# A change to a kernel

A Trainium2 kernel in raw Bass. Each change is traced through the code before it is run; then its result is given, and at the end why.

## The inputs

From the reference program:

~~~python
D_MODEL = 1024
BATCH = 1
SEQ = 256
DEPTH = 2
CHUNK = 64
N_A_LAYERS = DEPTH // 2
N_B_LAYERS = DEPTH - N_A_LAYERS
MLA_HEADS = 8
Q_LORA = 384
KV_LORA = 256
NOPE_DIM = 128
ROPE_DIM = 64
V_DIM = 128
ROPE_THETA = 10000.0
Q_BLOCK = 128
B_HEADS = 16
B_HEAD_DIM = 64
LEFT_CHUNKS = 8
BAND = (LEFT_CHUNKS + 1) * CHUNK
MAX_REL = 256
REL_TABLE = MAX_REL + CHUNK
D_FF = -(-8 * D_MODEL // (3 * 256)) * 256
EPS = 1e-6
DEPTH_2 = 1
HEAD_DIM = 64
N_HEADS_MOBA = 8
N_HEADS_SB = 8
MOBA_WIDTH = N_HEADS_MOBA * HEAD_DIM
SB_WIDTH = N_HEADS_SB * HEAD_DIM
N_BRANCHES = 2
IN_WIDTH = 3 * MOBA_WIDTH + 3 * SB_WIDTH + N_BRANCHES * D_MODEL
MOBA_BLOCK = 256
MOBA_TOPK = 3
MOBA_Q_CHUNK = 16
SB_Q_BLOCK = 128
D_FF_2 = 2816
CONV_WIDTH = 3
REL_BUCKETS = 32
REL_MAX_DIST = 128
NORM_EPS = 1e-6
NEG_INF = -1e30
_drawn_inputs = setup_inputs
def setup_inputs(seed=0):
    out = dict(first_inputs(seed))
    for name, value in second_inputs(seed + 1).items():
        if name != "x":
            out[name + "_2"] = value
    return out
def setup_inputs(seed=0):
    import zlib
    import numpy as np
    out = dict(_drawn_inputs(seed))
    spreads = {}
    factors = {'b_ada_2': 3.148, 'g_mix_2': 5.045, 'rel_bias_2': 3.852, 'g_ffn_2': 2.79, 'b_conv_2': 8.0}
    for name, (base, spread) in spreads.items():
        noise = np.random.default_rng([zlib.crc32(name.encode()), seed]).standard_normal(out[name].shape)
        drawn = base * np.exp(spread * noise) if base else spread * noise
        out[name] = __import__('jax').numpy.asarray(drawn.astype(out[name].dtype))
    for name, factor in factors.items():
        out[name] = (out[name] * factor).astype(out[name].dtype)
    return out
~~~

## The kernel

This version passes the check below. Parts that the changes do not touch are left out, as marked.

~~~python
import itertools
from contextlib import ExitStack
import numpy as np
import concourse.bass as bass
from concourse import mybir
F32 = mybir.dt.float32
F32R = mybir.dt.float32r
I32 = mybir.dt.int32
ALU = mybir.AluOpType
ACT = mybir.ActivationFunctionType
T = 256
P = 128
# ... lines 13 to 15 left out
PIECE = 16
# ... lines 17 to 34 left out
STREAM = [("wa", 56), ("wuk", 16), ("wuv", 16), ("wuq", 36), ("wo0", 64), ("gu0", 352), ("dn0", 176),
          ("wkv_v", 64), ("wkv_k", 64), ("wq1", 64), ("wo1", 64), ("gu1", 352), ("dn1", 176),
          ("win_v", 64), ("win_k", 64), ("win_q", 64), ("win_g", 128), ("wbr", 64), ("wout", 64),
          ("up2", 704 // 2), ("dn2", 176)]
FINE = ("wa", "wuk", "wuv", "wuq", "wo0", "dn0", "wkv_v", "wkv_k", "wq1", "wo1", "dn1", "win_k", "win_q", "win_g")
def _stream():
    pieces, fed, left = [], 0, [("ada", "wada", i * PIECE, PIECE) for i in range(24)]
# ... lines 42 to 54 left out
PIECES = _stream()
WEIGHTS = [i for i, p in enumerate(PIECES) if p[0] == "w"]
FIRST, COUNT = {}, dict(STREAM)
for _w, _i in enumerate(WEIGHTS):
    FIRST.setdefault(PIECES[_i][1], _w)
def _hi_parts(w):
    _, name, _, k = PIECES[WEIGHTS[w]]
    step = 4 if w == 0 else 8 if name in FINE else 16
    return [(c, min(c + step, k)) for c in range(0, k, step)]
def _lo_parts(w):
    _, name, _, k = PIECES[WEIGHTS[w]]
# ... lines 66 to 69 left out
def _soft_steps(pairs):
    pairs = list(pairs)
    for i in range(-2, len(pairs)):
        now, nxt, new = ((pairs[j:j + 1] if j >= 0 else []) for j in (i, i + 1, i + 2))
        for p in new:
            yield "scores", p
        for p in now:
            yield "values", p
        for p in nxt:
            yield "scale", p
        for p in new:
            yield "exp", p
        for p in now:
            yield "chunk", p
        for p in nxt:
            yield "turn", (p, 0)
            yield "turn", (p, 1)
def _stick_steps(pairs):
    pairs = list(pairs)
    for i in range(-2, len(pairs)):
        now, nxt, new = ((pairs[j:j + 1] if j >= 0 else []) for j in (i, i + 1, i + 2))
        for p in now:
            yield "values", p
        for p in new:
            yield "sticks", p
        for p in now:
            yield "chunk", p
        for p in nxt:
            yield "sums", p
def _mixed(units, steps, paces, pair_at, chunk_name, per=1):
    steps, ahead, done, made, credit = iter(steps), [], set(), set(), 0.0
    def peek():
        if not ahead:
            ahead.extend([s for s in [next(steps, None)] if s is not None])
        return ahead[0] if ahead else None
    def taken():
        step = ahead.pop(0)
        if step[0] == "chunk":
            made.update(range(step[1] * per, (step[1] + 1) * per))
        return step
    for unit in units:
        if unit[0] == chunk_name:
            while unit[1] // 8 not in made:
                peek()
                yield taken()
        yield unit
        done.add(unit)
        credit += paces[unit[0]]
        while peek() is not None and (credit >= 1 or ahead[0][0] in ("scale", "exp", "chunk")):
# ... lines 119 to 123 left out
            yield taken()
    while peek() is not None:
        yield taken()
# ... lines 127 to 140 left out
    def tick(self, *events):
        self.n += self.step
        for event in events:
            self.at[event] = self.n
        return self.sem
# ... lines 146 to 148 left out
    def wait_ge(self, signal, event):
        if self.counted:
            self.reach(signal, signal.at[event])
# ... lines 152 to 157 left out
class Uncounted:
    def wait_ge(self, *_):
        return self
    def then_inc(self, sem, n):
        return self
    def matmul(self, *_, **__):
        return self
    def transpose(self, *_, **__):
        return self
    def activation(self, *_, **__):
        return self
    def preload_act_table_set(self, *_):
        return self
    def tensor_tensor(self, *_, **__):
        return self
    def tensor_scalar(self, *_, **__):
        return self
    def scalar_tensor_tensor(self, *_, **__):
        return self
    def tensor_tensor_reduce(self, *_, **__):
        return self
    def tensor_copy(self, *_, **__):
        return self
    def reciprocal(self, *_, **__):
        return self
    def memset(self, *_, **__):
        return self
    def affine_select(self, *_, **__):
        return self
    def dma_start(self, *_, **__):
        return self
def build(nc, a):
    ctx = ExitStack()
    with ctx:
        def sb(name, shape, dt=F32, scope=ctx):
            return scope.enter_context(nc.sbuf_tensor("s_" + name, shape, dt))
        def shift(n, scope=ctx):
            shifts.append(sb(f"shift{len(shifts)}", [P, n // 4], F32, scope))
        class S:
            pass
# ... lines 198 to 206 left out
        hh = sb("hh", [P, 8, T], F32R)
        hl = sb("hl", [P, 8, T], F32R)
# ... lines 209 to 215 left out
        mask0 = sb("mask0", [P, T])
# ... lines 217 to 219 left out
        ident = sb("ident", [P, P])
# ... lines 221 to 226 left out
        banks = [ctx.enter_context(nc.psum_tensor(f"bank{i}", [P, 512], F32)) for i in range(8)]
        cosb, sinb, posi = adacc[:, 0:T], adacc[:, T:2 * T], adacc[:, 2 * T:3 * T].bitcast(I32)
        sqb = [yb[:, 2 * i:2 * i + 2, :] for i in range(4)]
        class Att:
            def __init__(self, scope, tag, nq, nk, out=None, probs=None):
                self.oh, self.ol = out or (sb("oh" + tag, [P, 8, T], F32R, scope), sb("ol" + tag, [P, 8, T], F32R, scope))
                self.Q, self.K = sb("Q" + tag, [P, nq, T], F32, scope), sb("K" + tag, [P, nk, T], F32, scope)
# ... lines 234 to 243 left out
        for layer in range(3):
# ... lines 245 to 247 left out
        with ExitStack() as scope:
            A1 = Att(scope, "1", 8, 8, (hh, hl), yb[:, 0:3, :].rearrange("p a b -> p (a b)").rearrange("p (a b) -> p a b", a=2))
# ... lines 250 to 260 left out
        S.cols_in, S.pos_in = signal("cols_in", 16), signal("pos_in", 16)
        S.x_in = [signal(f"x_in{i}", 16) for i in range(2)]
        S.relb_in, S.relm_in = signal("relb_in", 16), signal("relm_in", 16)
        S.raw_in = [signal(f"raw_in{i}", 16) for i in range(RAW)]
        S.first_in = [signal(f"first_in{i}", 16) for i in range(3)]
        S.out_stored = signal("out_stored", 16)
        S.const = signal("const_made")
        S.bias = signal("bias_made")
        S.past = signal("past_only_made")
        S.gemm = signal("product_made")
        S.sums = signal("sums_made")
        S.attn = signal("attention_product_made")
        S.hi = signal("weight_high_made")
        S.xhi = signal("x_high_made")
        S.square = signal("squares_made")
        S.rms = signal("rms_made")
        S.act_out = signal("act_evicted")
        S.soft = signal("act_softmax_made")
        S.trig = signal("act_table_made")
        S.act_tmp = signal("act_tmp_made")
        S.lo = signal("weight_low_made")
        S.ada = signal("ada_product_made")
        S.mod = signal("modulation_made")
        S.xlo = signal("x_low_made")
        S.sqsum = signal("square_sum_made")
        S.dve_out = signal("dve_evicted")
        S.resid = signal("residual_made")
        S.score = signal("biased_scores_made")
        S.rot = signal("rope_made")
        S.dve_tmp = signal("dve_tmp_made")
        S.result = signal("result_made")
# ... lines 292 to 298 left out
        def sync_program(e, counted):
# ... lines 300 to 302 left out
            last = {name: WEIGHTS[FIRST[name] + -(-n // PIECE) - 1] for name, n in STREAM}
            w_of = {i: w for w, i in enumerate(WEIGHTS)}
            for i, (kind, name, at, k) in enumerate(PIECES):
                old = i - RAW
                if old >= 0 and PIECES[old][0] == "ada":
                    q.wait_ge(S.ada, old)
# ... lines 309 to 321 left out
                if i == last["dn0"] + RAW:
                    q.wait_ge(S.gemm, ("dn0", 6))
                    e.dma_start(bias1[:, :, :], a["relb"]).then_inc(S.relb_in.tick("relb"), 16)
                if i == last["dn1"] + RAW:
# ... lines 326 to 331 left out
        def tensor_program(e, counted):
            q = Once(e, counted)
            freed = {}
            def take(b, signal, event):
                if b in freed:
                    q.wait_ge(*freed[b])
                freed[b] = (signal, event)
                return banks[b]
            def weight(name, t, n=1):
                w, c = FIRST[name] + t // PIECE, t % PIECE
                part = next(i for i, (lo, hi) in enumerate(_lo_parts(w)) if lo <= c < hi)
                q.wait_ge(S.lo, (w, part))
                s, at = w % SPLIT, slice(c * P, (c + n) * P)
                return whi[s][:, at], wlo[s][:, at], w if c + n == PIECES[WEIGHTS[w]][3] else None
            def product(name, t, out, xh, xl, k, first, last, event=None):
                hi, lo, used = weight(name, t)
                e.matmul(out, hi, xh[:, k, :], start=first, stop=False, skip_group_check=True)
                e.matmul(out, hi, xl[:, k, :], start=False, stop=False, skip_group_check=True)
                m = e.matmul(out, lo, xh[:, k, :], start=False, stop=last, skip_group_check=True)
                if used is not None or event is not None:
                    m.then_inc(S.gemm.tick(("used", used), event), 1)
            def lead(name, m, nk, xh, xl, made, bs, by):
                for i, b in enumerate(bs):
                    take(b, by, (name, 2 * i))
                    bank_of[name, 2 * i] = b
                for k in range(nk):
                    q.wait_ge(S.xlo, (made, k))
                    for j in range(m):
# ... lines 360 to 366 stand in the diff
                    for k in range(nk):
# ... lines 368 to 373 stand in the diff
                    bank_of[name, g, tb] = bs[tb]
                for k in range(nk):
                    hi, lo, used = weight(name, (g * nk + k) * 4, 4)
                    q.wait_ge(S.xlo, (made, k))
                    for tb in range(2):
                        xk = slice(tb * P, (tb + 1) * P)
                        out = banks[bs[tb]][:, :]
                        e.matmul(out, xh[:, k, xk], hi, start=k == 0, stop=False)
                        e.matmul(out, xh[:, k, xk], lo, start=False, stop=False)
                        m = e.matmul(out, xl[:, k, xk], hi, start=False, stop=k == nk - 1)
                    if used is not None or k == nk - 1:
                        m.then_inc(S.gemm.tick(("used", used), (name, g) if k == nk - 1 else None), 1)
            def sums(s, b, late=(), acc=True, columns=False):
                out = take(b, S.act_tmp, ("log", s))
                bank_of["sums", s] = b
                first = True
                if acc:
                    sq = sqacc[ACC_OF[s]]
                    q.wait_ge(S.square, (s, 0))
                    if (s, "sum") in S.sqsum.at or not counted:
                        q.wait_ge(S.sqsum, (s, "sum"))
                    for half in range(2):
                        m = e.matmul(out[:, 0:T], ones[:, :], sq[:, half * T:(half + 1) * T], start=first, stop=True,
                                     skip_group_check=True)
                        first = False
                for i, src in late:
                    q.wait_ge(S.square, (s, i))
                    for half in range(2):
                        m = e.matmul(out[:, 0:T], ones[:, :], src[:, half, :], start=first, stop=True,
                                     skip_group_check=True)
                        first = False
                if columns:
                    for b in range(2):
                        e.matmul(out[:, T + b:T + b + 1], sq[:, b * P:(b + 1) * P], ones[:, 0:1], start=True, stop=False)
# ... lines 408 to 420 stand in the diff
                for a in range(2):
                    b = next(ring)
                    pair_banks.append(take(b, S.score, (s, p, a)))
                    bank_of[s, "scores", p, a] = b
                for i, heads in enumerate(parts):
                    last = i == len(parts) - 1
                    for blk, cols_, rows in ((0, slice(0, P), P), (1, slice(P, 384), T)):
                        for a, (x, y) in enumerate(heads):
                            m = e.matmul(pair_banks[a][:, cols_], x[:, blk * P:(blk + 1) * P], y[:, 0:rows],
                                         start=i == 0 and blk == 0, stop=last, skip_group_check=True)
                            if last and blk == 1:
                                m.then_inc(S.attn.tick((s, "scores", p, a)), 1)
            def turn(s, A, p, a):
                b = next(ring)
                bank = take(b, S.soft, (s, "turned", p, a))
                bank_of[s, "turn", p, a] = b
                q.wait_ge(S.score, (s, p, "scaled", a))
                for i in range(3):
                    m = e.transpose(bank[:, i * P:(i + 1) * P], A.S[p % 2][:, a, i * P:(i + 1) * P], ident[:, :])
                m.then_inc(S.attn.tick((s, "turn", p, a)), 1)
            def values(s, A, p, dv, probs, v_event, p_signal, p_event, b=None):
                b = next(ring) if b is None else b
                bank = take(b, S.xlo, (s, p))
                bank_of[s, "values", p] = b
                q.wait_ge(S.act_out, v_event)
                q.wait_ge(p_signal, p_event)
                for kb, keys in ((0, slice(0, T)), (1, slice(T, 384))):
                    for a in range(2):
                        v = A.V[:, kb, (2 * p + a) * dv:(2 * p + a + 1) * dv]
                        if dv == P:
                            out, first = bank[:, a * T + kb * P:(a + 1) * T], a == 0 and kb == 0
                        else:
                            out, first = bank[a * dv:(a + 1) * dv, kb * P:T], kb == 0
                        m = e.matmul(out, v, probs[:, a, keys], start=first, stop=kb == 1, skip_group_check=True)
                m.then_inc(S.attn.tick((s, "values", p)), 1)
            def out_chunk(name, t, xh, xl, made):
                k, j = t // 8, t % 8
                if t == 0:
                    for i in range(4):
                        take(i, S.resid, (name, 2 * i + 1))
                        bank_of[name, 2 * i] = i
                q.wait_ge(S.xlo, (made, "o", k))
                product(name, t, banks[j // 2][:, (j % 2) * T:(j % 2 + 1) * T], xh, xl, k, k == 0 and j % 2 == 0, k == 7,
                        (name, j - 1) if k == 7 and j % 2 == 1 else None)
# ... lines 465 to 470 stand in the diff
            sums("kv", 6, columns=True)
            for n in (2, 4, 6):
                tiles("wuk", n, 2, 2, cqh, cql, "cq", (5, 0, 1)[n // 2 - 1], S.dve_out)
            tokens("wuv", 0, 2, cqh, cql, "cq", (2, 3))
            tokens("wuv", 1, 2, cqh, cql, "cq", (4, 5))
            def mla_parts(p):
                heads = [(h, 32 * (h % 4), h // 4) for h in (2 * p, 2 * p + 1)]
                return ([[(A0.Q[:, h, :], A0.K[:, h, :]) for h, lo, c in heads]] +
                        [[(A0.Q[lo:lo + 32, 8 + 2 * part + c, :], A0.K[lo:lo + 32, 8 + part, :]) for h, lo, c in heads]
                         for part in range(2)])
            for step, i in _order0():
                if step == "wuq":
                    n, k = i // 3, i % 3
                    if n % 2 == 0 and k == 0:
                        take((0, 1, 2, 3)[n // 2 % 4], S.dve_out, ("wuq", n))
                        bank_of["wuq", n] = (0, 1, 2, 3)[n // 2 % 4]
                    q.wait_ge(S.xlo, ("cq", 2 + k))
                    product("wuq", i, banks[bank_of["wuq", n - n % 2]][:, (n % 2) * T:(n % 2 + 1) * T], cqh[:, 2:5, :],
                            cql[:, 2:5, :], k, k == 0, k == 2, ("wuq", n - 1) if n % 2 == 1 and k == 2 else None)
                    if i == 5:
                        sums("q", 6)
                elif step == "wo0":
                    out_chunk("wo0", i, A0.oh, A0.ol, "o0")
                elif step == "scores":
                    q.wait_ge(S.dve_out, ("wuk", 2 * i))
                    q.wait_ge(S.dve_out, ("wuq", 4 + 2 * i))
                    q.wait_ge(S.rot, "k")
                    q.wait_ge(S.rot, ("q", i // 2))
                    scores("o0", i, mla_parts(i))
                elif step == "turn":
                    turn("o0", A0, *i)
# ... lines 502 to 515 stand in the diff
                sums(f"z{layer}", 4, late=[(3, sq_late)])
            def lead_dn(name, layer):
                take(0, S.resid, (name, 1))
                bank_of[name, 0] = 0
                for k in range(NF):
                    q.wait_ge(S.xlo, (f"p{layer}", k))
                    for j in range(2):
                        product(name, 2 * k + j, banks[0][:, j * T:(j + 1) * T], ph[layer], pl[layer], k,
                                k == 0 and j == 0, k == NF - 1, (name, 0) if k == NF - 1 and j == 1 else None)
            feed_forward(0, "h1", sqb[3])
            ada_sums(0, 7)
            for g in range(2):
                tokens("wkv_v", g, 8, hh, hl, "h2", ((5, 6), (7, 0))[g])
                if g == 0:
                    sums("x2", 4, columns=True)
            for n in (0, 2, 4, 6):
                tiles("wkv_k", n, 2, 8, hh, hl, "h2", (1, 2, 3, 5)[n // 2], S.dve_out)
            def half_parts(A, p):
                return [[(A.Q[lo:lo + 64, p, :], A.K[lo:lo + 64, p, :]) for lo in (0, 64)]]
            for step, i in _order1():
                if step == "wq1":
                    n, k = (i % 2, i // 2) if i < 16 else (i // 8, i % 8)
                    if i % 16 == 0:
                        take(i // 16, S.dve_out, ("wq1", n))
                        bank_of["wq1", n] = i // 16
                    q.wait_ge(S.xlo, ("qx", k))
                    product("wq1", i, banks[i // 16][:, (n % 2) * T:(n % 2 + 1) * T], qh, ql, k,
                            k == 0 and (i >= 16 or n == 0), k == 7,
                            ("wq1", n - 1) if n % 2 == 1 and k == 7 else None)
                elif step == "wo1":
                    out_chunk("wo1", i, A1.oh, A1.ol, "o1")
                elif step == "scores":
                    q.wait_ge(S.dve_out, ("wkv_k", i // 2 * 2))
                    q.wait_ge(S.dve_out, ("wq1", i // 2 * 2))
                    scores("o1", i, half_parts(A1, i))
                elif step == "turn":
                    turn("o1", A1, *i)
# ... lines 553 to 561 stand in the diff
                tiles("win_k", n, 2, 8, hh, hl, "h4", (1, 2, 3, 5)[n // 2], S.act_out)
            ring = itertools.cycle((3, 4, 5, 6, 7))
            for step, i in _order2():
                if step in ("win_q", "win_g"):
                    n, k = i // 8, i % 8
                    if n % 2 == 0 and k == 0:
                        bank_of[step, n] = n // 2 % 3
                        take(n // 2 % 3, S.act_out, (step, n))
                    q.wait_ge(S.xlo, ("h4", k))
                    product(step, i, banks[n // 2 % 3][:, (n % 2) * T:(n % 2 + 1) * T], hh, hl, k, k == 0, k == 7,
                            (step, n - 1) if n % 2 == 1 and k == 7 else None)
                elif step == "scores":
                    q.wait_ge(S.act_out, ("win_k", i // 2 * 2))
                    q.wait_ge(S.act_out, ("win_q", i // 2 * 2))
                    scores("o2", i, half_parts(A2, i))
                elif step == "turn":
                    turn("o2", A2, *i)
                elif step == "sticks":
                    q.wait_ge(S.act_out, ("win_k", i // 2 * 2))
                    q.wait_ge(S.act_out, ("win_q", i // 2 * 2))
                    (heads,) = half_parts(A2, i)
                    pair_banks = []
                    for a in range(2):
                        b = 3 + 2 * (i % 2) + a
                        pair_banks.append(take(b, S.dve_tmp, ("least", i, a)))
                        bank_of["sticks", i, a] = b
                    for a, (x, y) in enumerate(heads):
                        e.matmul(pair_banks[a][:, 0:T], y[:, 0:P], x, start=True, stop=True, skip_group_check=True)
                    for a, (x, y) in enumerate(heads):
                        e.matmul(pair_banks[a][:, T:384], y[:, P:T], x[:, P:T], start=False, stop=True,
                                 skip_group_check=True).then_inc(S.attn.tick(("sticks", i, a)), 1)
                elif step == "sums":
                    for a in range(2):
                        bank, r = banks[bank_of["sticks", i, a]], A2.PT[i % 2][:, a, :]
                        q.wait_ge(S.past, ("keep", i, a))
                        e.matmul(bank[:, 0:T], tri[:, :], r[:, 0:T], start=False, stop=False, skip_group_check=True)
                        e.matmul(bank[:, P:T], negones[:, :], r[:, T:384], start=False, stop=False,
                                 skip_group_check=True)
                        e.matmul(bank[:, T:384], tri[:, :], r[:, T:384], start=False, stop=True,
                                 skip_group_check=True).then_inc(S.attn.tick(("sums", i, a)), 1)
                elif step == "values" and i < 4:
                    values("o2", A2, i, 64, A2.PT[i % 2], ("win_v", 0, 1), S.soft, ("o2", "turned", i, 1))
                elif step == "values":
                    values("o2", A2, i, 64, A2.S[i % 2], ("win_v", 1, 1), S.past, ("stick", i, 1), 7)
            for n in range(8):
                bank = take(n % 4, S.dve_tmp, ("gated", n))
                bank_of["wbr", n] = n % 4
                for b in range(2):
                    for k in range(4):
                        q.wait_ge(S.xlo, ("o2", "o", 4 * b + k))
                        product("wbr", n * 8 + b * 4 + k, bank[:, b * T:(b + 1) * T], A2.oh[:, 4 * b:4 * b + 4, :],
                                A2.ol[:, 4 * b:4 * b + 4, :], k, k == 0, k == 3,
                                ("wbr", n) if b == 1 and k == 3 else None)
            lead("wout", 4, 8, hh, hl, "mix", (4, 5), S.resid)
# ... lines 616 to 622 stand in the diff
            bank_of["dn2", 0] = 0
            for k in range(NF):
                q.wait_ge(S.xlo, ("p2", k))
                for j in range(2):
                    product("dn2", 2 * k + j, banks[0][:, j * T:(j + 1) * T], ph[2], pl[2], k, k == 0 and j == 0,
                            k == NF - 1, ("dn2", 0) if k == NF - 1 and j == 1 else None)
            for n in (2, 4, 6):
                tiles("dn2", n, 2, NF, ph[2], pl[2], "p2", n // 2, S.resid)
            sums("x6", 4, late=[(3, sqb[1])])
        def scalar_program(e, counted):
            q = Once(e, counted)
            parts = [(w, i, c) for w in range(len(WEIGHTS)) for i, c in enumerate(_hi_parts(w))]
            def hi_part(limit):
                if not parts or parts[0][0] >= limit:
                    return False
                w, i, (c0, c1) = parts.pop(0)
                p = WEIGHTS[w]
                if w == 0 and i < 3:
                    q.wait_ge(S.first_in[i], 0)
                else:
                    q.wait_ge(S.raw_in[p % RAW], p)
                if w >= SPLIT:
                    q.wait_ge(S.gemm, ("used", w - SPLIT))
                at = slice(c0 * P, c1 * P)
                e.activation(whi[w % SPLIT][:, at], raw[p % RAW][:, at], ACT.Copy).then_inc(S.hi.tick((w, c0)), 1)
                for c in range(c0, c1):
                    S.hi.at[w, c] = S.hi.n
                return True
            def hi_all(limit):
                while hi_part(limit):
                    pass
            sq_free = {}
            def square(s, i, src, into=None, freed=None):
# ... lines 656 to 662 left out
                sq_free[key] = freed
                e.activation(into, src, ACT.Square).then_inc(S.square.tick((s, i)), 1)
            def rms(s, w=T):
                bank = banks[bank_of["sums", s]]
                q.wait_ge(S.sums, s)
# ... lines 668 to 685 left out
            def turned(s, A, p, a):
                bank = banks[bank_of[s, "turn", p, a]]
# ... lines 688 to 691 left out
            def chunk(s, A, p, n):
                bank = banks[bank_of[s, "values", p]]
                q.wait_ge(S.attn, (s, "values", p))
                e.activation(A.oh[:, n * p:n * (p + 1), :], bank[:, 0:n * T], ACT.Copy).then_inc(S.xhi.tick((s, p)), 1)
            def tokens_out(name, g, V, R=None):
                for tb in range(2):
                    bank = banks[bank_of[name, g, tb]]
# ... lines 699 to 706 left out
            def pair_out(name, n, to):
                bank = banks[bank_of[name, n]]
# ... lines 709 to 711 left out
            def y_squares(s, name, ring):
                for i in range(4):
                    bank = banks[bank_of[name, 2 * i]]
                    q.wait_ge(S.gemm, (name, 2 * i))
                    if i == 0:
                        square(s, 0, bank[:, :], None, (S.sums, s))
                    elif i < 3:
                        square(s, i, pair(bank), ring[i - 1], (S.sqsum, (s, i)))
                    else:
                        square(s, 3, pair(bank), ring[2], (S.sums, s))
                    yield i
            def x_squares(s, ring):
                for i in range(4):
                    q.wait_ge(S.resid, (s, 2 * i + 1))
                    if i == 0:
                        square(s, 0, xT[:, 0:2, :], None, (S.sums, s))
                    else:
                        square(s, i, xT[:, 2 * i:2 * i + 2, :], ring[i - 1], (S.sqsum, (s, i)))
            for k in range(8):
                q.wait_ge(S.x_in[k // 4], "x")
                q.wait_ge(S.cols_in, "cols")
                e.activation(hh[:, k, :], xT[:, k, :], ACT.Copy, scale=col("pre0", k)).then_inc(S.xhi.tick(("h0", k)), 1)
# ... lines 734 to 740 left out
            q.wait_ge(S.const, "ready")
# ... lines 742 to 746 left out
            hi_all(_used_up("wa", 32) + SPLIT)
            rms("x0")
            def low_rank_high(f):
                q.wait_ge(S.dve_out, ("cq", f))
# ... lines 751 to 757 left out
            q.wait_ge(S.sums, "x0")
            e.activation(sqacc[0][:, :], cq[:, 2:4, :], ACT.Square).then_inc(S.square.tick(("q", 0)), 1)
            hi_all(_used_up("wa", 48) + SPLIT)
# ... lines 761 to 763 left out
            hi_all(_used_up("wa", 56) + SPLIT)
# ... lines 765 to 787 left out
            for i in y_squares("y0", "wo0", (3, 2, 1)):
                pass
            def add_normed_high(s, made, gain):
                for j in range(8):
                    q.wait_ge(S.resid, (s, j))
                    e.activation(hh[:, j, :], xT[:, j, :], ACT.Copy, scale=col(gain, j)).then_inc(
                        S.xhi.tick((made, j)), 1)
# ... lines 795 to 816 left out
            def down(layer, s, ring):
                d = f"dn{layer}"
                squares = y_squares(s, d, ring)
                for t in range(16, 177, 16):
                    if t < 176:
                        hi_all(_used_up(d, t) + SPLIT)
                    if t // 44 > (t - 16) // 44:
                        next(squares)
# ... lines 825 to 854 left out
            for i in y_squares("y1", "wo1", (3, 2, 1)):
                pass
# ... lines 857 to 863 left out
            for i in range(4):
                q.wait_ge(S.resid, ("x4", 2 * i + 1))
                square("x4", i, xT[:, 2 * i:2 * i + 2, :], i, (S.sums, "x4"))
            rms("x4")
            def modulated_high(s, made, s0):
                for j in range(8):
                    q.wait_ge(S.dve_tmp, (made, j))
                    e.activation(hh[:, j, :], tmp[j % 7][:, :], ACT.Identity,
                                 bias=modv[:, s0 + j:s0 + j + 1]).then_inc(S.xhi.tick((made, j)), 1)
# ... lines 873 to 883 left out
            for step, i in _order2():
# ... lines 885 to 893 left out
                elif step == "sticks":
                    both = A2.S[i % 2]
                    q.wait_ge(S.attn, ("o2", "values", i - 2) if i >= 6 else ("o2", "turn", i - 2, 1))
                    for a in range(2):
                        bank = banks[bank_of["sticks", i, a]]
# ... lines 899 to 906 left out
                elif step == "sums":
# ... lines 908 to 918 left out
            for n in range(8):
                hi_all(_used_up("wbr", 8 * n + 8) + SPLIT)
                q.wait_ge(S.dve_tmp, ("mix", n))
                e.activation(hh[:, n, :], tmp[n % 3][:, :], ACT.Copy).then_inc(S.xhi.tick(("mix", n)), 1)
            def x_pair_squares(s, i, ring):
                q.wait_ge(S.resid, (s, 2 * i))
                src = xT[:, 2 * i:2 * i + 2, :]
                if i == 0:
                    square(s, 0, src, None, (S.sums, s))
                else:
                    square(s, i, src, ring[i - 1], (S.sums, s) if i == 3 else (S.sqsum, (s, i)))
# ... lines 930 to 939 left out
            def gelu_high(n):
                q.wait_ge(S.dve_tmp, ("up2", "prod", n))
                e.activation(ph[2][:, n, :], tmp[3 + n % 3][:, :], ACT.Copy).then_inc(S.xhi.tick(("p2", n)), 1)
            for n in range(NF):
                hi_all(_used_up("up2", 16 * (n + 1)) + SPLIT)
                bank = banks[bank_of["up2", 2 * n]]
                q.wait_ge(S.gemm, ("up2", 2 * n))
# ... lines 947 to 950 left out
                e.activation(tmp[3 + n % 3][:, :], bank[:, 0:T], ACT.Identity, scale=col("cw2", n),
                             bias=col("cb", n)).then_inc(S.act_tmp.tick(("up2", "val", n)), 1)
                if n >= 3:
                    q.wait_ge(S.dve_tmp, ("up2", "prod", n - 3))
                e.activation(tmp[n % 3][:, :], bank[:, T:2 * T], ACT.Identity, scale=col("cw2", NF + n),
                             bias=col("cb", NF + n)).then_inc(S.act_tmp.tick(("up2", "gate", n)), 1)
                q.wait_ge(S.dve_out, ("up2", 2 * n))
                e.activation(tmp[n % 3][:, :], tmp[n % 3][:, :], ACT.Gelu_apprx_tanh).then_inc(
                    S.act_tmp.tick(("up2", "gelu", n)), 1)
# ... lines 960 to 968 left out
        def vector_program(e, counted):
# ... lines 970 to 972 left out
            for i, (kind, name, at, k) in enumerate(PIECES):
                if kind == "w":
                    parts += [("w", w_of[i], j, c) for j, c in enumerate(_lo_parts(w_of[i]))]
                else:
                    parts += [("ada", i, at // PIECE, None)]
            def lo_part(limit):
# ... lines 979 to 984 left out
                if kind == "ada":
# ... lines 986 to 992 left out
            def lo_all(limit):
                while lo_part(limit):
                    pass
            def ada_product(i, at):
# ... lines 997 to 1000 left out
                if kc == 0:
                    if g > 0:
                        q.wait_ge(S.sums, ("ada", g - 1))
# ... lines 1004 to 1007 left out
                else:
                    q.wait_latest(S.ada)
                    m = e.scalar_tensor_tensor(out=adacc[:, :], in0=src, scalar=cact[:, kc:kc + 1], in1=adacc[:, :],
                                               op0=ALU.mult, op1=ALU.add)
                m.then_inc(S.ada.tick(i, ("group", g)), 1)
            def ada_bias(g):
                bank = banks[bank_of["ada", g]]
                q.wait_ge(S.sums, ("ada", g))
# ... lines 1016 to 1024 left out
            def low_scaled(src, gain, oh, ol, made, k):
                q.wait_ge(S.xhi, (made, k))
                e.scalar_tensor_tensor(out=ol, in0=src, scalar=gain, in1=oh.bitcast(F32), op0=ALU.mult,
                                       op1=ALU.subtract).then_inc(S.xlo.tick((made, k)), 1)
            def biased(s, A, p, bias, b_signal, b_event):
# ... lines 1030 to 1033 left out
                for a in range(2):
                    bank, sc, added = banks[bank_of[s, "scores", p, a]], A.S[p % 2][:, a, :], bias(2 * p + a)
# ... lines 1036 to 1056 left out
            def chunk(s, A, p, n):
                bank = banks[bank_of[s, "values", p]]
# ... lines 1059 to 1063 left out
            def scaled_out(name, n, m, R, s, to):
                bank = banks[bank_of[name, n]]
# ... lines 1066 to 1069 left out
                i.then_inc(S.dve_out.tick((name, n)), 1)
# ... lines 1071 to 1082 left out
            def add_normed(s, name, gain, nxt, made=None, pre=None):
                R = Rs[R_OF[s]]
                q.wait_ge(S.rms, s)
                for j in range(8):
                    bank = banks[bank_of[name, j - j % 2]]
# ... lines 1088 to 1096 left out
                    if made is not None and j >= 1:
                        low_scaled(xT[:, j - 1, :], col(pre, j - 1), hh[:, j - 1, :], hl[:, j - 1, :], made, j - 1)
                if made is not None:
                    low_scaled(xT[:, 7, :], col(pre, 7), hh[:, 7, :], hl[:, 7, :], made, 7)
            for k in range(8):
                q.wait_ge(S.x_in[k // 4], "x")
                low_scaled(xT[:, k, :], col("pre0", k), hh[:, k, :], hl[:, k, :], "h0", k)
# ... lines 1104 to 1119 left out
            for c, (const, x, y) in enumerate(((C1, ang, r_), (C2, r_, ang), (C3, ang, r_))):
                q.wait_ge(S.rot, f"r{4 + c}")
                e.scalar_tensor_tensor(out=y[:, :], in0=k_[:, :], scalar=-const, in1=x[:, :], op0=ALU.mult,
# ... lines 1123 to 1126 left out
            def low_rank(f, n, j):
                bank = banks[bank_of["wa", n]]
                q.wait_ge(S.gemm, ("wa", n))
                q.wait_ge(S.rms, "x0")
                src = bank[:, j * T:(j + 1) * T]
                e.tensor_tensor(cq[:, f, :] if f < 5 else tmp[f - 2][:, :], src, Rs[0][:, 0:T], ALU.mult).then_inc(
                    S.dve_out.tick(("cq", f), ("wa", n)), 1)
# ... lines 1134 to 1136 left out
            lo_all(_used_up("wa", 32) + SPLIT)
# ... lines 1138 to 1145 left out
            lo_all(_used_up("wa", 48) + SPLIT)
# ... lines 1147 to 1151 left out
            lo_all(_used_up("wa", 56) + SPLIT)
# ... lines 1153 to 1155 left out
            q.wait_ge(S.dve_out, ("cq", 6))
            rotate(tmp[3][:, :], tmp[4][:, :], A0.K[:, 8, :], A0.K[:, 9, :], "k")
            lo_all(_used_up("wuv", 16) + SPLIT)
            for step, i in _order0():
                if step == "wuq":
                    if i % 2 == 1:
                        lo_part(_used_up("wuq", i) + SPLIT)
                    if i % 6 == 5:
                        n = i // 6 * 2
                        scaled_out("wuq", n, 2, Rs[2], "q", lambda m: A0.Q[:, QCHUNK[m], :])
                        if n < 4:
                            c = n // 2
                            q.wait_ge(S.dve_out, ("wuq", n))
# ... lines 1169 to 1174 left out
                elif step == "scores":
                    biased("o0", A0, i, lambda h: mask0, S.const, "ready")
# ... lines 1177 to 1179 left out
                elif step == "chunk":
                    chunk("o0", A0, i, 2)
            square_sum("y0", 1, sqb[3])
            square_sum("y0", 2, sqb[2])
            add_normed("y0", "wo0", "post0", "x1", "h1", "fpre0")
            for i, b in ((1, 0), (2, 3), (3, 2)):
                square_sum("x1", i, sqb[b])
            lo_all(_used_up("wo0", 64) + SPLIT)
            lo_all(_used_up("gu0", 16) + SPLIT)
            def swiglu(layer, s):
                g, R = f"gu{layer}", Rs[R_OF[s]]
                for n in range(NF):
                    bank = banks[bank_of[g, 2 * n]]
                    q.wait_ge(S.gemm, (g, 2 * n))
                    q.wait_ge(S.rms, s)
                    if n >= 3:
                        q.wait_ge(S.dve_tmp, (g, "prod", n - 3))
                        q.wait_ge(S.xlo, (f"p{layer}", n - 3))
                    else:
                        q.wait_ge(S.resid, ({"x1": "x1", "x3": "x3"}[s], 7))
                    e.tensor_tensor(tmp[n % 3][:, :], bank[:, 0:T], R[:, 0:T], ALU.mult).then_inc(
                        S.dve_tmp.tick((g, "gate", n)), 1)
                    e.tensor_tensor(tmp[3 + n % 3][:, :], bank[:, T:2 * T], R[:, 0:T], ALU.mult).then_inc(
                        S.dve_out.tick((g, 2 * n)), 1)
                    if n >= 2:
                        swiglu_low(layer, n - 2)
                    if n >= 1:
# ... lines 1207 to 1213 stand in the diff
                swiglu_low(layer, NF - 1)
            def swiglu_product(layer, n):
                g = f"gu{layer}"
                q.wait_ge(S.dve_out, (g, 2 * n))
                q.wait_ge(S.act_tmp, (g, "silu", n))
                e.tensor_tensor(tmp[3 + n % 3][:, :], tmp[3 + n % 3][:, :], tmp[n % 3][:, :], ALU.mult).then_inc(
                    S.dve_tmp.tick((g, "prod", n)), 1)
            def swiglu_low(layer, n):
                q.wait_ge(S.xhi, (f"p{layer}", n))
                e.tensor_tensor(pl[layer][:, n, :], tmp[3 + n % 3][:, :], ph[layer][:, n, :].bitcast(F32),
                                ALU.subtract).then_inc(S.xlo.tick((f"p{layer}", n)), 1)
            def down(layer, s, ring):
                d = f"dn{layer}"
                for t in range(16, 177, 16):
                    if t < 176:
                        lo_all(_used_up(d, t) + SPLIT)
                    n = t // 44 - 1
                    if n > (t - 16) // 44 - 1 and n in (1, 2):
                        square_sum(s, n, sqb[ring[n - 1]])
            swiglu(0, "x1")
            down(0, "z0", (1, 0))
            add_normed("z0", "dn0", "fpost0", "x2", "h2", "kvsrc")
            ada_bias(0)
            for i, b in ((1, 2), (2, 1), (3, 0)):
                square_sum("x2", i, sqb[b])
            lo_all(_used_up("dn0", 176) + SPLIT)
# ... lines 1240 to 1277 left out
            def modulated(s, made, g0, s0):
# ... lines 1279 to 1281 left out
                for j in range(9):
                    if j < 8:
                        if j == 7:
                            q.wait_ge(S.xlo, (made, 0))
                        e.scalar_tensor_tensor(out=tmp[j % 7][:, :], in0=xT[:, j, :], scalar=gs2[:, g0 + j:g0 + j + 1],
                                               in1=R[:, 0:T], op0=ALU.mult, op1=ALU.mult).then_inc(
                            S.dve_tmp.tick((made, j)), 1)
                    if j >= 1:
                        i = j - 1
                        q.wait_ge(S.xhi, (made, i))
                        e.scalar_tensor_tensor(out=hl[:, i, :], in0=tmp[i % 7][:, :], scalar=modv[:, s0 + i:s0 + i + 1],
                                               in1=hh[:, i, :].bitcast(F32), op0=ALU.add, op1=ALU.subtract).then_inc(
                            S.xlo.tick((made, i)), 1)
# ... lines 1295 to 1301 left out
            for step, i in _order2():
# ... lines 1303 to 1310 left out
                elif step == "sticks":
                    q.wait_ge(S.attn, ("sums", i - 2, 1) if i >= 6 else ("o2", "values", i - 2))
                    for a in range(2):
                        bank, r = banks[bank_of["sticks", i, a]], A2.PT[i % 2][:, a, :]
# ... lines 1315 to 1322 left out
                elif step == "sums":
                    for a in range(2):
                        bank = banks[bank_of["sticks", i, a]]
                        q.wait_ge(S.attn, ("sums", i, a))
# ... lines 1327 to 1330 left out
            def mixed_low(n):
                q.wait_ge(S.xhi, ("mix", n))
                e.tensor_tensor(hl[:, n, :], tmp[n % 3][:, :], hh[:, n, :].bitcast(F32), ALU.subtract).then_inc(
                    S.xlo.tick(("mix", n)), 1)
            lo_all(_used_up("win_g", 128) + SPLIT)
            for n in range(8):
                u, v = tmp[n % 3], tmp[3 + n % 3]
                bank = banks[bank_of["wbr", n]]
# ... lines 1339 to 1351 left out
            def add_gated(name, s, n, gate0):
                bank = banks[bank_of[name, n]]
# ... lines 1354 to 1371 left out
            lo_all(_used_up("up2", 16) + SPLIT)
            def gelu_product(n):
                q.wait_ge(S.dve_out, ("up2", 2 * n))
                q.wait_ge(S.act_tmp, ("up2", "gelu", n))
                e.tensor_tensor(tmp[3 + n % 3][:, :], tmp[3 + n % 3][:, :], tmp[n % 3][:, :], ALU.mult).then_inc(
                    S.dve_tmp.tick(("up2", "prod", n)), 1)
# ... lines 1378 to 1381 left out
            for n in range(NF):
                bank = banks[bank_of["up2", 2 * n]]
                v, g = tmp[3 + n % 3], tmp[n % 3]
                q.wait_ge(S.act_tmp, ("up2", "gate", n))
                for shift, name in ((1, "cw1"), (2, "cw0")):
                    if shift == 2:
                        q.wait_ge(S.dve_tmp, ("up2", "conv", n))
# ... lines 1389 to 1392 left out
                    if shift == 1:
                        m.then_inc(S.dve_tmp.tick(("up2", "conv", n)), 1)
                m.then_inc(S.dve_out.tick(("up2", 2 * n)), 1)
                if n >= 2:
                    gelu_low(n - 2)
                if n >= 1:
                    gelu_product(n - 1)
                    lo_all(_used_up("up2", 16 * (n + 1)) + SPLIT)
# ... lines 1401 to 1417 left out
        def gpsimd_program(e, counted):
# ... lines 1419 to 1423 left out
            e.memset(mask0[:, :], 0.0)
            e.memset(ident[:, :], 0.0)
            e.memset(tri[:, :], -1.0).then_inc(S.const.tick("set"), 1)
            q.wait_ge(S.const, "set")
            e.memset(mask0[0:64, 192:256], NEG)
            e.affine_select(out=ident[:, :], in_=ident[:, :], compare_op=ALU.not_equal, fill=1.0, base=0,
                            pattern=[[-1, P]], channel_multiplier=1)
            e.affine_select(out=tri[:, :], in_=tri[:, :], compare_op=ALU.is_ge, fill=0.0, base=0, pattern=[[-1, P]],
                            channel_multiplier=1).then_inc(S.const.tick("ready"), 1)
# ... lines 1433 to 1446 left out
            for step, i in _order2():
                for a in range(2):
# ... lines 1449 to 1451 left out
                    elif step == "sums":
# ... lines 1453 to 1459 left out
        with nc.Block() as block:
            @block.tensor
            def _(e):
                tensor_program(e, True)
            @block.scalar
            def _(e):
                scalar_program(e, True)
            @block.vector
            def _(e):
                vector_program(e, True)
            @block.gpsimd
            def _(e):
                gpsimd_program(e, True)
            @block.sync
            def _(e):
# ... lines 1475 to 1479 left out
def _lead(tiles, m=4):
    n, k = tiles.shape[:2]
    return np.concatenate([tiles[:m].swapaxes(0, 1).reshape(m * k, P, P), tiles[m:].reshape(-1, P, P)])
def _by_chunk(tiles):
    return tiles.swapaxes(0, 1)
def _pieces(tiles):
    tiles = tiles.reshape(-1, P, P)
    return np.concatenate([tiles[i:i + PIECE].transpose(1, 0, 2).reshape(-1) for i in range(0, len(tiles), PIECE)])[None]
# ... lines 1488 to 1498 left out
def _host(i):
# ... lines 1500 to 1512 left out
    wa = f["mla_w_a"][0]
    k1, k2 = wa[:, 640:672], wa[:, 672:704]
    o["wa"] = _pieces(_lead(_tiles(np.concatenate([wa[:, 384:640], wa[:, :384]] + [k1] * 4 + [k2] * 4, axis=1))))
# ... lines 1516 to 1541 left out
    o["up2"] = _pieces(_lead(_both(up[:, :FF], up[:, FF:])))
# ... lines 1543 to 1559 left out
~~~

## The check

Each version is built for the chip and then run in the instruction-level simulator with its race detector on. The run must end, and the outputs must be finite and agree with the reference within bounds. A version can fail by a data race, a semaphore race, a deadlock, NaN or inf, wrong values, a read of memory that it has not written, or a refusal by the build. The simulator fills memory that was never written with NaN and refuses most reads of bytes that still belong to an earlier tile.

## Change 1, to the kernel above

~~~diff
--- before.py
+++ after.py
@@ -360,7 +360,7 @@
                         out = banks[bs[j // 2]][:, (j % 2) * T:(j % 2 + 1) * T]
                         product(name, k * m + j, out, xh, xl, k, k == 0 and j % 2 == 0, k == nk - 1,
                                 (name, j - 1) if k == nk - 1 and j % 2 == 1 else None)
-            def tiles(name, n, m, nk, xh, xl, made, b, by, last=0):
+            def tiles(name, n, m, nk, xh, xl, made, b, by, last=0, between=iter(())):
                 out = take(b, by, (name, n + last))
                 bank_of[name, n] = b
                 for j in range(m):
@@ -368,6 +368,8 @@
                         q.wait_ge(S.xlo, (made, k))
                         product(name, (n + j) * nk + k, out[:, j * T:(j + 1) * T], xh, xl, k, k == 0, k == nk - 1,
                                 (name, n) if j == m - 1 and k == nk - 1 else None)
+                        if k % 2 == 1:
+                            next(between, None)
             def tokens(name, g, nk, xh, xl, made, bs):
                 for tb in range(2):
                     take(bs[tb], S.act_out, (name, g, tb))
@@ -408,13 +410,24 @@
                         m = e.matmul(out[:, T + b:T + b + 1], sq[:, T + b * P:T + (b + 1) * P], ones[:, 0:1],
                                      start=False, stop=True)
                 m.then_inc(S.sums.tick(s), 1)
-            def ada_sums(g, b):
+            def ada_columns(g, b):
                 out = take(b, S.mod, g)
                 bank_of["ada", g] = b
                 q.wait_ge(S.ada, ("group", g))
                 for j in range(16):
                     m = e.matmul(out[:, j:j + 1], adacc[:, j * P:(j + 1) * P], ones[:, 0:1], start=True, stop=True)
-                m.then_inc(S.sums.tick(("ada", g)), 1)
+                    if j == 15:
+                        m.then_inc(S.sums.tick(("ada", g)), 1)
+                    yield j
+            def ada_sums(g, b):
+                for j in ada_columns(g, b):
+                    pass
+            def keep_warm(n, b):
+                if b in freed:
+                    q.wait_ge(*freed[b])
+                q.wait_ge(S.const, "ready")
+                for _ in range(n):
+                    e.matmul(banks[b][:, 0:T], ident[:, :], mask0[:, :], start=True, stop=True, skip_group_check=True)
             ring = itertools.cycle((4, 5, 6, 7))
             def scores(s, p, parts):
                 pair_banks = []
@@ -465,6 +478,9 @@
             q.wait_ge(S.const, "ready")
             lead("wa", 4, 8, hh, hl, "h0", (0, 1), S.dve_out)
             sums("x0", 7)
+            keep_warm(5, 3)
+            weight("wa", 32)
+            keep_warm(1, 3)
             tiles("wa", 4, 2, 8, hh, hl, "h0", 2, S.dve_out)
             tiles("wa", 6, 1, 8, hh, hl, "h0", 3, S.dve_out)
             tiles("wuk", 0, 2, 2, cqh, cql, "cq", 4, S.dve_out)
@@ -502,14 +518,18 @@
                 elif step == "values":
                     values("o0", A0, i, P, A0.PT[i % 2], ("wuv", i // 2, 1), S.soft, ("o0", "turned", i, 1))
             sums("y0", 4, late=[(3, sqb[1])])
+            keep_warm(7, 7)
             def feed_forward(layer, made, sq_late):
                 g, d = f"gu{layer}", f"dn{layer}"
                 lead(g, 4, 8, hh, hl, made, (5, 6), S.dve_out)
+                weight(g, 32)
                 sums({0: "x1", 1: "x3"}[layer], 0)
+                columns = ada_columns(1, 0)
                 for n in range(4, 2 * NF, 2):
-                    tiles(g, n, 2, 8, hh, hl, made, (7, 1, 2, 3, 4, 5, 6)[n // 2 % 7], S.dve_out)
-                    if layer == 1 and n == 32:
-                        ada_sums(1, 0)
+                    tiles(g, n, 2, 8, hh, hl, made, (7, 1, 2, 3, 4, 5, 6)[n // 2 % 7], S.dve_out,
+                          between=columns if layer == 1 and n >= 32 else iter(()))
+                    if layer == 1 and n == 34:
+                        keep_warm(1, 0)
                 lead_dn(d, layer)
                 for n in (2, 4, 6):
                     tiles(d, n, 2, NF, ph[layer], pl[layer], f"p{layer}", n // 2, S.resid, 1)
@@ -553,9 +573,11 @@
                 elif step == "values":
                     values("o1", A1, i, 64, A1.PT[i % 2], ("wkv_v", i // 4, 1), S.soft, ("o1", "turned", i, 1))
             sums("y1", 4, late=[(3, sqb[1])])
+            keep_warm(7, 7)
             feed_forward(1, "h3", sqb[3])
             ada_sums(2, 7)
             sums("x4", 5, late=[(i, sqb[i]) for i in range(4)], acc=False)
+            keep_warm(6, 6)
             for g in range(2):
                 tokens("win_v", g, 8, hh, hl, "h4", ((6, 4), (7, 0))[g])
             for n in (0, 2, 4, 6):
@@ -616,7 +638,10 @@
             for n in (4, 6):
                 tiles("wout", n, 2, 8, hh, hl, "mix", (6, 7)[n // 2 - 2], S.resid)
             sums("x5", 0, late=[(3, sqb[1])])
+            keep_warm(6, 3)
             lead("up2", 4, 8, hh, hl, "h5", (1, 2), S.dve_out)
+            weight("up2", 32)
+            keep_warm(1, 3)
             for n in range(4, 2 * NF, 2):
                 tiles("up2", n, 2, 8, hh, hl, "h5", (3, 4, 5, 6, 7, 1, 2)[n // 2 % 7], S.dve_out)
             take(0, S.resid, ("dn2", 0))
@@ -1207,7 +1232,7 @@
                         swiglu_product(layer, n - 1)
                     if n >= 1:
                         lo_all(_used_up(g, 16 * (n + 1)) + SPLIT)
-                    if layer == 1 and n == 17:
+                    if layer == 1 and n == 18:
                         ada_bias(1)
                 swiglu_low(layer, NF - 2)
                 swiglu_product(layer, NF - 1)
~~~

### Trace

1. The hunks, in order.
 - `tiles` gains `between` and calls `next(between, None)` after each product with odd `k`.
 - `ada_sums` is split into a generator `ada_columns`, which takes bank b, waits on S.ada, ticks S.sums at j == 15 and yields 16 times, plus a wrapper that drains it. `keep_warm(n, b)` is new: it waits on `freed[b]` and S.const, then writes n dummy [P, T] results into bank b.
 - After `sums("x0", 7)`: warm 5 on bank 3, `weight("wa", 32)`, warm 1 on bank 3.
 - After `sums("y0", 4, ...)`: warm 7 on bank 7. In `feed_forward`: `weight(g, 32)`, columns of group 1 on bank 0 spread over tiles from n = 32 in layer 1, and warm 1 on bank 0 after n == 34.
 - After `sums("y1", 4, ...)`: warm 7 on bank 7. After `sums("x4", ...)`: warm 6 on bank 6.
 - After `sums("x5", 0, ...)`: warm 6 on bank 3. After the `up2` lead: `weight("up2", 32)` and warm 1 on bank 3.
 - Vector: `ada_bias(1)` moves from n == 17 to n == 18.

2. Are the dummy operands legal and written? `ident` is [P, P] and `mask0` is [P, T], both F32 in SBUF, and the output `banks[b][:, 0:T]` is 256 fp32 of one 512-column bank. NEG is defined on a line left out, but the version that passes already reads `mask0` in `biased("o0", ...)`. The operands are in order.

3. Can a dummy spoil bits or data in the bank? `start=True` clears written-bits over that bank's touched quadrants, as the Trainium skill's PSUM page states. Here the bank would have to hold an open group, or results that another engine has not yet read, for harm. Bank 3 at the first call is not in `freed`, since only 0, 1 and 7 have been taken. The next user, `tiles("wa", 6, ...)`, opens with `start` at k == 0 on the same engine, and matmuls complete in program order. That call closes.

4. Do the other dummy banks have satisfied releases?
 - Bank 7 after `y0` and `y1`: the last ring user's release is an attention event (S.score, S.soft or S.xlo), and all of those must be served before the out-projection finishes, so no later tensor work is needed.
 - Bank 6 after `x4`: 40 // 2 % 7 = 6 selects bank 6 for tile 40, so the release is (S.dve_out, ("gu1", 40)), long past by `dn1`.
 - Bank 3 after `x5`: `wbr` n = 7 took bank 3 with ("gated", 7), which precedes the mix chunks that `wout` needs.
 - Bank 3 inside `up2`: same entry, unless a left-out line takes it. Its later tile n = 28 has index 14 % 7 = 0, bank 3, and takes it afresh.

5. Do the early `weight(..., 32)` waits stall? Each only waits on S.lo for piece FIRST + 2. The vector engine runs `lo_all(_used_up("gu0", 16) + SPLIT)` before `swiglu`, ahead of any wait on the sums; for layer 1 and `up2` a similar call is printed or left out. SPLIT is left out too. The printed lines raise no certain fault here.

6. When do the generator's 16 steps run? D_FF = 2816, so NF = 22 and the loop covers n = 4, 6, ..., 42. Each `tiles` call has m = 2 and nk = 8, hence 16 products and 8 odd k. For n = 32 the first `next` (j = 0, k = 1) runs `take(0, S.mod, 1)`, waits for S.ada ("group", 1), and issues columns 0 to 7 over the call. For n = 34 the eight further calls issue columns 8 to 15, the last after its final product, where S.sums ticks ("ada", 1). Tiles 36 to 42 find the generator exhausted and use the default None. The column count is right. The columns go to bank 0 while the open tile group sits in bank 2 or 3, so their `start` bits do not touch it.

7. What is `freed[0]` just after tile n = 34? `sums("x3", 0)` had put (S.act_tmp, ("log", "x3")) there. The generator's `take(0, S.mod, 1)` at tile 32 replaced it with (S.mod, 1). The tile banks are (7, 1, 2, 3, 4, 5, 6), so none overwrites entry 0. `keep_warm(1, 0)` then runs `if b in freed: q.wait_ge(*freed[b])`, which is a wait for S.mod event 1, placed in the tensor queue ahead of tile n = 36.

8. Who ticks S.mod event 1, and can it do so while the tensor queue is held? It is the release of the bank that `ada_bias(1)` reads; its tick is on lines 1016 to 1024, left out, but the key (S.mod, g) passed to `take` fixes its meaning as that reader's release. The printed call for g = 1 is the one in `swiglu`, under `layer == 1 and n == 18`.

9. Running the vector loop around it: trip n = 17 opens with `q.wait_ge(S.gemm, ("gu1", 34))`, which tile 34 supplies. The trip finishes without calling `ada_bias(1)`, because the condition now names 18. Trip n = 18 opens with `q.wait_ge(S.gemm, ("gu1", 36))`. That event is ticked by the final product of `tiles("gu1", 36, ...)`, which the tensor queue issues only after the wait of step 7.

10. Could the cycle be opened by anything else? The vector stream is one in-order queue, so `ada_bias(1)` at the end of trip 18 cannot pass the wait at its start. The tensor stream is in order too, and its semaphore wait has no alternative. `Once.wait_ge` in the counted pass reaches for `signal.at[event]`, and nothing earlier on tensor has waited for mod event 1, so the wait is not elided. Under the former n == 17 the chain would have been fed by tile 34 alone; with n == 18 it is not. The circle is: tensor waits for S.mod 1, vector waits for ("gu1", 36), and that product stands behind the tensor wait.

11. Weighing: the operands, bank contents and other dummy calls close from printed lines, and the hidden SPLIT leaves only minor doubt. The circular wait in layer 1 does not depend on timing and stands on every schedule, so it is met before any output can be compared. The forecast is a hang in the second feed-forward, with the tensor engine held before tile 36.

Verdict before the run: it deadlocks (chance of passing: 3 in 100).

### Result

The version deadlocked.

~~~text
DeadlockException: Deadlock detected!
simulate(): machine quiescent with 13 timeline(s) still parked — deadlock:
  Core 0: DVE waits for PE, PE waits for DVE.
  Core 0: DVE is stuck at I-11202 (EventSemaphore, just before kernel.py:1225): product_made (Sem117) is 101 and must be >= 102. PE I-4465 (Matmult, kernel.py:350) would add 1, but comes 49 instructions after I-4415, where PE is stuck; 87 more instructions would add to it.
  Core 0: PE is stuck at I-4415 (Matmult, kernel.py:430): modulation_made (Sem130) is 1 and must be >= 2. DVE I-11212 (TensorTensor, kernel.py:1041) would add 1, but comes 7 instructions after I-11202, where DVE is stuck; 2 more instructions would add to it.
  Core 0: PL is stuck at I-12098 (TensorScalarPtr, kernel.py:1463): relm_in (Sem105) is 0 and must be >= 16. SP I-12403 (DMACopy, kernel.py:327) would add 16, but comes 18 instructions after I-12367, where SP is stuck.
  Core 0: ACT is stuck at I-9227 (Activation, kernel.py:672): product_made (Sem117) is 101 a
~~~

## Trying a fix

Steps 7 to 10 found it: PE at kernel.py:430 is `keep_warm(1, 0)`, needing modulation_made 2 but holding 1. DVE, before line 1225, needs product_made 102 from tile 36, 49 instructions behind PE. A repair must issue tile 36 before that wait; the ACT line is cut off.

~~~diff
--- before.py
+++ after.py
@@ -529,5 +529,5 @@
                     tiles(g, n, 2, 8, hh, hl, made, (7, 1, 2, 3, 4, 5, 6)[n // 2 % 7], S.dve_out,
                           between=columns if layer == 1 and n >= 32 else iter(()))
-                    if layer == 1 and n == 34:
+                    if layer == 1 and n == 38:
                         keep_warm(1, 0)
                 lead_dn(d, layer)
~~~

Tile 36 now reaches trip 18 of `swiglu`, so `ada_bias(1)` can release bank 0 before the dummy product waits for it after tile 38. Tiles 36 and 38 use other banks, and `lead_dn` takes bank 0 only later. The left-out weight scheduling must also let trip 18 finish; its printed limit covers products through tile 36. A fault in the later dummy calls could still show, but each release there precedes its wait. Chance of passing: 90 in 100.

The patched version passed the check.

The run confirms that PE and DVE both get past the second feed-forward and that the remaining dummies end cleanly; the patched version was not run on a chip. The patch cures the fault: the wait that guards the unread columns in bank 0 stays. It gives up the dummy's place right after the columns, now two tiles later. Restoring `ada_bias(1)` at `n == 17` would, by the printed lines, also open the circle, so it is not true that a repair must issue tile 36 before that wait.

## Why change 1 failed

The deciding rule, that a wait cannot be met by work queued behind it, comes from the code and the message. Before the change the columns were issued whole after tile 32 and read in trip 17. The next wait on bank 0's release was `take(0, S.resid, (name, 1))` in `lead_dn`, behind every tile of the loop. A chip, not run, would hang too, since the skill page on hangs names unsatisfiable semaphore waits as a cause.

The trace in hindsight. The trace's forecast was right. Steps 7 and 9 decided it, and they hold.

Recounted: 22 trips, 8 + 8 columns over tiles 32 and 34, bank 6 for tile 40, and bank 0 nowhere in the tile tuple.

Step 8 rested on the left-out tick, which the message confirms as a DVE instruction behind the stuck one. Step 5 left the SPLIT lines open: PE passed the early `weight` waits for "wa", "gu0" and "gu1" before sticking, and the patched version's run passed the one for "up2" as well.

To carry over. When a change adds a wait to one in-order queue, or moves the work that the wait needs to a later place in another queue, list everything which that other queue waits for before that work, and check that none of it is issued behind the new wait. Here the wait came with a dummy write that takes a bank through its `freed` entry. Either the reader or the dummy can be moved to break such a circle, as long as the wait that guards the unread columns is kept.
